# A change to a kernel

A Trainium2 kernel in raw Bass. Each change is traced through the code before it is run; then its result is given, and at the end why.

## The inputs

From the reference program:

~~~python
D_MODEL = 1024
BATCH = 1
SEQ = 512
DEPTH = 1
N_META = 16
BLOCK_Q = 128
EPS = 1e-6
NEG_INF = -1e30
SSM_WIDTH = D_MODEL // 2
SSM_GROUP = 16
SSM_GROUPS = SSM_WIDTH // SSM_GROUP
SSM_STATE = 64
DT_MIN = 1e-3
DT_MAX = 1e-1
ATT_HEADS = 4
QK_DIM = 64
V_DIM = 2 * QK_DIM
ATT_WIDTH = ATT_HEADS * V_DIM
QK_COLS = ATT_HEADS * 2 * QK_DIM
IN_COLS = SSM_WIDTH + 2 * QK_COLS + ATT_WIDTH + 2 * D_MODEL
SPLITS = (SSM_WIDTH,
          SSM_WIDTH + QK_COLS,
          SSM_WIDTH + 2 * QK_COLS,
          SSM_WIDTH + 2 * QK_COLS + ATT_WIDTH,
          SSM_WIDTH + 2 * QK_COLS + ATT_WIDTH + D_MODEL)
D_FF = ((8 * D_MODEL // 3 + 127) // 128) * 128
CONV_W = 3
DEPTH_2 = 2
GLA_HEADS = 4
GLA_DK = D_MODEL // 2 // GLA_HEADS
GLA_DV = D_MODEL // GLA_HEADS
GLA_GATE_RANK = 16
GLA_TAU = 16.0
GLA_CHUNK = 64
NSA_HEADS = 16
NSA_GROUPS = 4
NSA_HPG = NSA_HEADS // NSA_GROUPS
NSA_HEAD_DIM = D_MODEL // NSA_HEADS
CMP_BLOCK = 32
CMP_STRIDE = 16
CMP_HIDDEN = 256
SLC_BLOCK = 64
def setup_inputs(seed=0):
    out = dict(first_inputs(seed))
    for name, value in second_inputs(seed + 1).items():
        if name != "x":
            out[name + "_2"] = value
    return out
def setup_inputs(seed=0):
    import zlib
    import numpy as np
    out = dict(_drawn_inputs(seed))
    spreads = {}
    factors = {'ssm_a_re': 200.0,
     'ssm_glu_b': 8.0,
     'conv_b': 3.193,
     'gla_norm_g_2': 3.464,
     'nsa_cmp_pe_2': 3.792,
     'ssm_a_im': 10.739,
     'ssm_log_dt': 2.73,
     'ssm_b_re': 11.721,
     'ssm_b_im': 19.061,
     'ssm_c_re': 11.363,
     'ssm_c_im': 14.065}
    for name, (base, spread) in spreads.items():
        noise = np.random.default_rng([zlib.crc32(name.encode()), seed]).standard_normal(out[name].shape)
        drawn = base * np.exp(spread * noise) if base else spread * noise
        out[name] = __import__('jax').numpy.asarray(drawn.astype(out[name].dtype))
    for name, factor in factors.items():
        out[name] = (out[name] * factor).astype(out[name].dtype)
    return out
~~~

## The kernel

This version passes the check below. Parts that the changes do not touch are left out, as marked.

~~~python
from contextlib import ExitStack, contextmanager
import itertools
import math
import numpy as np
import concourse.bass as bass
from concourse import mybir
F32 = mybir.dt.float32
I32 = mybir.dt.int32
U32 = mybir.dt.uint32
F32R = mybir.dt.float32r
ALU = mybir.AluOpType
ACT = mybir.ActivationFunctionType
AX = mybir.AxisListType
P = 128
D = 1024
KD = D // P
SEQ = 512
META = 16
T1 = SEQ + META
HALF = T1 // 2
TT = SEQ // P
# ... lines 22 to 32 left out
NH = 16
NG = 4
NCMP = 31
# ... lines 36 to 48 left out
    half = np.zeros((P, P), np.float32)
# ... lines 50 to 81 left out
    swap = np.zeros((P, P), np.float32)
# ... lines 83 to 98 left out
        at, out = 0, {}
# ... lines 100 to 125 left out
    def slot(self, n):
        return self.ring[:, n % RING, :]
    def retire(self, n, ins):
        ins.then_inc(self.used, 1)
        self.n_used += 1
        self.free[n] = (self.used, self.n_used)
    def retired_by(self, n, sem, value):
        self.free[n] = (sem, value)
# ... lines 134 to 143 left out
    def arrived(self, pe, n):
        pe.wait_ge(self.landed[n % RING], self.target[n])
class Split:
    def __init__(self, W, nc, ws, slabs, sizes, hi_done, lo_done, read_by):
        self.W, self.nc, self.ws, self.slabs, self.sizes = W, nc, ws, slabs, sizes
        self.hi_done, self.lo_done, self.read_by, self.slots = hi_done, lo_done, read_by, ws.shape[1]
# ... lines 150 to 164 left out
THREE = ((0, 0), (0, 1), (1, 0))
def slab_view(k, w):
    return lambda s: s[:, 0:k * w].rearrange("p (k w) -> p k w", k=k)
# ... lines 168 to 179 left out
class Program:
    def __init__(self, nc, A, places1, places2, root):
        self.nc, self.A, self.p1, self.p2, self.root, self.stage_sems = nc, A, places1, places2, root, []
        self.ps = root.enter_context(nc.psum_tensor("ps", [P, 8, 512], F32))
        self.ring = self.sb(root, "ring", [P, RING, 2048])
        self.ident = self.sb(root, "ident", [P, P])
# ... lines 186 to 192 left out
        self.W = Weights(self.ring, self.sems("slab_landed", *range(RING)), self.sem("slab_used"))
# ... lines 194 to 198 left out
        self.W.held = self.n_moe[0][NGRP * EG][0]
# ... lines 200 to 207 left out
        self.W.free = {n: None for n in self.W.free}
# ... lines 209 to 212 left out
    def sems(self, tag, *names):
        return [self.sem(f"{tag}_{x}") for x in names]
    def sb(self, ctx, name, shape, dt=F32):
        return ctx.enter_context(self.nc.sbuf_tensor(name, shape, dt))
# ... lines 217 to 231 left out
        for it in range(len(units) + 2):
# ... lines 233 to 274 left out
        self.n_cmp = [self.cmp_slabs(A["nsa_w_cmp_k1_2"][0]), self.cmp_slabs(A["nsa_w_cmp_v1_2"][0])]
# ... lines 276 to 279 left out
        for bank, a, b in spans:
# ... lines 281 to 285 left out
    def fm_product3(self, w, col, x, out, done, m=P):
        n = x[0].shape[1]
        for k in range(n):
            for a, b in THREE:
                ins = self.nc.tensor.matmul(out, w[a][:, k, col:col + m], x[b][:, k].bitcast(F32R),
                                            start=(k == 0 and a == b), stop=(k == n - 1 and a == 1))
        return ins.then_inc(done, 1)
# ... lines 293 to 309 left out
    def tm_product(self, pe, slabs, lhsT, done, before=0, bank_free=None):
# ... lines 311 to 362 left out
    def norm_stage(self, tag, tiles, src, dst, dstT, kind, gam, bet, eps, loads=(), to_dram=None, dstT_lo=None):
        nc, ps, W = self.nc, self.ps, self.W
# ... lines 365 to 471 left out
    def residual(self, link, t, new, centred, scale=ALPHA):
        st, y = self.lst, self.h[:, t, :].rearrange("p (a c) -> p a c", a=2)
        link(self.nc.vector.scalar_tensor_tensor(y, y, scale, new, ALU.mult, ALU.add, accum_out=st[:, 3, t:t + 1]))
# ... lines 475 to 482 left out
    def front_stage(self, m):
        nc, ps, W, A, h = self.nc, self.ps, self.W, self.A, self.h
        with self.new_stage() as ctx:
# ... lines 486 to 686 left out
            def _(act):
# ... lines 688 to 709 left out
                for what, i in moves:
                    if what in "pmt":
                        c = turn[what, i]
                        b = 2 * (c % 2)
                        src = ps[:, b:b + 2, 0:HALF]
# ... lines 715 to 825 left out
            def _(dve):
# ... lines 827 to 831 left out
                def reduce_by(x, parts):
                    src = x
                    for c in parts:
                        link(V.scalar_tensor_tensor(pv["r"], pv["kf"], -c, src, ALU.mult, ALU.add))
                        src = pv["r"]
# ... lines 837 to 1049 left out
    def attend_stage(self, m):
        nc, ps, W = self.nc, self.ps, self.W
# ... lines 1052 to 1054 left out
        N = len(units)
# ... lines 1056 to 1060 left out
        with self.new_stage() as ctx:
# ... lines 1062 to 1067 left out
            m_done, s_done, s_read, maxed, exped, w_done, t_done, t_out, o_done, o_out, own = self.sems(
# ... lines 1069 to 1073 left out
            def _(pe):
                def attention(it):
# ... lines 1076 to 1094 left out
                    if 0 <= u < N:
# ... lines 1096 to 1100 left out
                        for b in range(i + 1):
                            n, c0 = KT[b]
                            to = ps[0:n, 2, 0:nq] if b == 0 else ps[:, 3, P * (b - 1):P * (b - 1) + nq]
# ... lines 1104 to 1224 left out
    def mix_stage(self, m):
        nc, ps, W, A, h = self.nc, self.ps, self.W, self.A, self.h
        with self.new_stage() as ctx:
# ... lines 1228 to 1230 left out
            pr_done, o_done = m["pr_done"], m["o_done"]
            yh, yl = sb(ctx, "mx_yh", [P, 4, T1]), sb(ctx, "mx_yl", [P, 4, T1])
            r, sg = m["qkT"][:, 0:4], m["qkT"][:, 4:6]
            mean128, gb, sub, loads, loaded = m["mean128"], m["gb"], m["sub"], m["mx_loads"], m["mx_loaded"]
# ... lines 1235 to 1409 left out
    def ffn_stage(self, hT, hlo, gT):
        nc, ps, W, A, h = self.nc, self.ps, self.W, self.A, self.h
        with self.new_stage() as ctx:
# ... lines 1413 to 1417 left out
            loaded, w_split, a_done, a_out, b_done, c_done, ge_done, g_done, own = self.sems(
# ... lines 1419 to 1499 left out
    def ffn_down_stage(self, gT):
        nc, ps, W, h = self.nc, self.ps, self.W, self.h
        with self.new_stage() as ctx:
            ws, xs = self.split_buffers(ctx, "fd")
            split_done, split_used, o_done, o_out, own = self.sems("fd", "split_done", "split_used", "o_done", "o_out", "own")
# ... lines 1505 to 1519 left out
    def first_block(self, stop=None):
        A, sb = self.A, self.sb
        with ExitStack() as ctx:
            with ExitStack() as mid:
                flat = self.h[:].rearrange("p t d -> p (t d)")
# ... lines 1525 to 1527 left out
                with ExitStack() as at:
# ... lines 1529 to 1533 left out
                    turn = {x: c for c, x in enumerate(mix_turns())}
                    read = [(m["proj_done"], f["p", 2 * i + 1] + 1) for i in range(6)] + [(m["proj_done"], f["t", 5 * j + 4] + 1) for j in range(2)]
# ... lines 1536 to 1560 left out
    def gla_project(self, m):
        nc, ps, W, A, h = self.nc, self.ps, self.W, self.A, self.h
        with self.new_stage() as ctx:
# ... lines 1564 to 1579 left out
            loaded, start, qk_done, qk_out, low_done, low_out, z_done, z_out, e_done, cs_done, eb_done, dd_done, et_done, \
                v_read, v_done, v_out, r_done, r_out, hi_done, lo_done, e_free, own, actown, kt_done, kt_out, s_done, s_out, kv_done, st_done, \
                o_done, o_out, sq_done, sq_sum, mean_done, mean_out, rs, o_ready, oh_done, ol_done, go_read, y_done, y_out = self.sems(
# ... lines 1583 to 1592 left out
            bank = (5, 6, 7, 0, 1, 2, 3, 4)
            units = [(hd, p) for hd in range(GH) for p in range(4)]
            N = len(units)
# ... lines 1596 to 1599 left out
            centred, zeroed = self.sems("gl", "centred", "zeroed")
# ... lines 1601 to 1903 left out
    def moe_stage(self, tag, units, next_held, xT, yb, first, ln_loads):
        nc, ps, W, A, h = self.nc, self.ps, self.W, self.A, self.h
        with self.new_stage() as ctx:
# ... lines 1907 to 1927 left out
            slot = sb(ctx, tag + "_slot", [P, TT], U32)
# ... lines 1929 to 1940 left out
            normed, turned, evac, rs, rh_done, rl_done, hot, xp_done, xp_out, gate_done, gw_done, aown = self.sems(
# ... lines 1942 to 1944 left out
            hot_done, hot_out, yh_out, yl_out, back_done, centred = self.sems(
# ... lines 1946 to 2397 left out
            def _(sp):
                for to, frm in loads:
                    sp.dma_start(to, frm).then_inc(loaded, 16)
# ... lines 2401 to 2405 left out
    def second_block(self, out, stop=None):
        A, sb = self.A, self.sb
        with ExitStack() as ctx:
            xT = sb(ctx, "xT", [P, KD, SEQ])
# ... lines 2410 to 2431 left out
            self.nsa(xT, gb, ln_loads(1, 0))
            if stop == "nsa":
                return
            self.moe_stage("m1", self.n_moe[1], None, xT, gb, False, ln_loads(1, 1))
            self.norm_stage("l3", TILES2, h, h, None, "summed", g, b, LN_EPS, to_dram=out[0])
    def nsa(self, xT, gb, next_loads):
        sb = self.sb
        m = {"xT": xT, "gb": gb, "ln_loads": next_loads}
        with ExitStack() as at:
# ... lines 2441 to 2447 stand in the diff
                self.nsa_project(m)
            m["vc"] = sb(at, "nvc", [P, NG, 256])
            m["pcT"] = sb(at, "npcT", [P, TT, NG, P])
# ... lines 2451 to 2453 left out
    def nsa_project(self, m):
        nc, ps, W, A = self.nc, self.ps, self.W, self.A
        with self.new_stage() as ctx:
            sb = self.sb
            x, kd = (m["xh"], m["xl"]), m["kd"]
            raw, t2 = (m["gb"][:, i].rearrange("p (a c) -> p a c", a=2) for i in range(2))
            cos, sin = self.h[:, TT, 0:SEQ], self.h[:, TT, SEQ:2 * SEQ]
            swap = sb(ctx, "np_swap", [P, P])
# ... lines 2462 to 2470 stand in the diff
            flat = [(self.n_nkv[j], i, (j, i)) for j in range(2) for i in range(2)]
            rope2 = [(self.n_nkv[2 + j], i, ("k", j, i)) for j in range(2) for i in range(2)]
            tiles = [("rope", *x) for x in rope] + [("flat", *x) for x in flat] + [("rope", *x) for x in rope2]
            NT = len(tiles)
            nrope = [sum(t[0] == "rope" for t in tiles[:i]) for i in range(NT + 1)]
            S = Split(W, nc, ws, self.n_nq + self.n_nkv + [self.n_gate] + self.n_nv, [2048] * 8 + [KD * 48] + [2048] * 2,
                      hi_done, lo_done, [(pr_done, 2 * i + 2) for i in range(8)] + [(g_done, 1)])
            block = ctx.enter_context(nc.Block())
            @block.tensor
            def _(pe):
                for it in range(NT + 1):
                    if it < NT:
                        kind, n, i, what = tiles[it]
                        w = S.both(pe, it // 2, slab_view(KD, 256))
                        if it >= 4:
                            r = nrope[it - 3]
                            if r:
                                pe.wait_ge(raw_out, r)
                            if it - 3 - r:
                                pe.wait_ge(kc_out, it - 3 - r)
                        self.fm_product3(w, i * P, x, ps[:, it % 4, :], pr_done)
                    u = it - 1
                    if u >= 0 and tiles[u][0] == "rope":
                        r = nrope[u]
                        if r == 0:
                            pe.wait_ge(loaded, 16 * len(loads))
                        pe.wait_ge(raw_out, r + 1)
                        if r >= 2:
                            pe.wait_ge(rope_done, r - 1)
# ... lines 2500 to 2514 stand in the diff
                            for a, b in THREE:
                                ins = nc.tensor.matmul(ps[:, (7, 0, 1, 2)[t], 256 * j:256 * j + 256],
                                                       x[a][:, k, P * t:P * (t + 1)].bitcast(F32R), w[b][:, k, :],
                                                       start=(k == 0 and a == b), stop=(k == KD - 1 and a == 1))
                    ins.then_inc(v_done, 1)
            @block.scalar
            def _(act):
                S.hi(act, 0)
                S.hi(act, 1)
                for it, (kind, n, i, what) in enumerate(tiles):
                    if kind == "rope":
                        r = nrope[it]
                        act.wait_ge(pr_done, it + 1)
                        if r >= 2:
                            act.wait_ge(cosd, r - 1)
                            act.wait_ge(sw_done, r - 1)
                        nc.scalar.copy(raw[:, r % 2], ps[:, it % 4, :]).then_inc(raw_out, 1)
                    if i:
# ... lines 2533 to 2540 stand in the diff
            def _(dve):
                link = Chain(dve, own)
# ... lines 2543 to 2545 left out
                dve.wait_ge(loaded, 16 * len(loads))
                for it, (kind, n, i, what) in enumerate(tiles):
                    if i:
                        S.lo(dve, it // 2 + 2)
                    if kind == "flat":
                        dve.wait_ge(pr_done, it + 1)
                        src = ps[:, it % 4, :].rearrange("p (n t e) -> p e n t", t=8, e=2)
# ... lines 2553 to 2559 stand in the diff
                                else:
                                    link(ins)
# ... lines 2562 to 2564 left out
                    scale = 0.125 if what[0] == "q" else 1.0
                    dve.wait_ge(raw_out, r + 1)
                    if r:
                        dve.wait_ge(rope_done, r)
                    V.scalar_tensor_tensor(t2[:, 0], raw[:, s], scale, cos[:], ALU.mult, ALU.mult).then_inc(cosd, 1)
                    dve.wait_ge(sw_done, r + 1)
                    link(V.scalar_tensor_tensor(t2[:, 1], ps[:, 4 + s, :], scale, sin[:], ALU.mult, ALU.mult))
                    dve.wait_ge(cosd, r + 1)
                    if what[0] == "q":
                        V.tensor_tensor(m["qT"][:, what[1], :], t2[:, 0], t2[:, 1], ALU.add).then_inc(rope_done, 1)
                    else:
                        for g in range(2):
                            q = slice(64 * g, 64 * g + 64)
                            ins = V.tensor_tensor(kd[q, what[1], 2 * what[2] + g, :], t2[q, 0], t2[q, 1], ALU.add)
                            if g:
                                ins.then_inc(rope_done, 1)
# ... lines 2581 to 2584 left out
            def _(pool):
                for to, frm in loads:
                    pool.dma_start(to, frm).then_inc(loaded, 16)
            @block.sync
            def _(sp):
                W.send(sp)
                for kv in range(2):
                    sp.wait_ge(kc_out, 2 * kv + 2)
# ... lines 2593 to 2600 stand in the diff
                        for g in range(2):
# ... lines 2602 to 2614 stand in the diff
            raw = sb(ctx, "cm_raw", [P, C4])
# ... lines 2616 to 2623 stand in the diff
                     (cs[:, 0:NCMP], self.const(2, "coscmp")), (cs[:, NCMP:2 * NCMP], self.const(2, "sincmp")),
                     (swap[:], self.const(2, "swap"))]
# ... lines 2626 to 2667 stand in the diff
                act.wait_ge(v_done, 1)
                for hh in range(4):
                    r = slice(32 * hh, 32 * hh + 32)
                    nc.scalar.copy(m["vc"][r, :, 64 * hh:64 * hh + 64], ps[r, 5, 0:256].rearrange("p (g d) -> p g d", g=NG))\
                        .then_inc(v_out, 1)
            @block.gpsimd
            def _(pool):
                nc.gpsimd.memset(h1v[:], 0.0).then_inc(zeroed, 1)
                nc.gpsimd.memset(m["vc"][:], 0.0).then_inc(zeroed, 1)
            @block.vector
            def _(dve):
                link = Chain(dve, own)
# ... lines 2680 to 2688 stand in the diff
                    else:
                        link(ins)
                dve.wait_ge(k_out, 1)
                def by4(x):
                    return x.rearrange("p (g n) -> p g n", g=4)
                def table(i):
                    return cs[:, i * NCMP:(i + 1) * NCMP].unsqueeze(1).broadcast_to([P, 4, NCMP])
                link(V.tensor_tensor(t1[:], by4(raw[:]), table(0), ALU.mult))
                dve.wait_ge(sw_done, 1)
                link(V.tensor_tensor(m["kcT"][:], by4(ps[:, 6, 0:C4]), table(1), ALU.mult))
                link(V.tensor_tensor(m["kcT"][:], m["kcT"][:], t1[:], ALU.add))
# ... lines 2700 to 2702 left out
    def nsa_attention(self, m):
        nc, ps, W = self.nc, self.ps, self.W
        with self.new_stage() as ctx:
            sb = self.sb
            qT, kd, vsw, gates, vc, pcT, kcT = m["qT"], m["kd"], m["vsw"], m["gates"], m["vc"], m["pcT"], m["kcT"]
            pc = [x.rearrange("p (h n) -> p h n", n=32) for y in (m["xT"][:, 6:8].rearrange("p a c -> p (a c)"), self.h[:, TT, :])
                  for x in (y[:, 0:512], y[:, 512:1024])]
            cst = sb(ctx, "na_cst", [P, TT, 3, NH])
            cmask = sb(ctx, "na_cmask", [P, TT, NCMP])
            anyb = sb(ctx, "na_any", [P, TT])
            loads = [(cmask[:], self.const(2, "cmpmask").rearrange("p (t n) -> p t n", t=TT)), (anyb[:], self.const(2, "cmpany"))]
            p = m["xT"][:, 0:6].rearrange("p (s e) c -> p s e c", e=2)
            pT = m["gb"][:].rearrange("p s (e c) -> p s e c", e=2)
            oh, ol = (sb(ctx, "na_" + n, [P, KD, SEQ]) for n in ("oh", "ol"))
            ws = sb(ctx, "na_ws", [P, 2, 2, 2048])
            st = sb(ctx, "na_st", [P, 4, 8])
            causal = sb(ctx, "na_causal", [P, P])
            cb, ib = (sb(ctx, "na_" + n, [P, P], mybir.dt.bfloat16) for n in ("cb", "ib"))
            loaded, masked, s_done, maxed, exped, scaled, t_done, t_out, pv_done, hi_out, lo_out, \
                hi_done, lo_done, w_read, y_done, centred, own = self.sems(
                    "na", "loaded", "masked", "s_done", "maxed", "exped", "scaled", "t_done", "t_out",
                    "pv_done", "hi_out", "lo_out", "hi_done", "lo_done", "w_read", "y_done", "centred", "own")
            c_loaded, c_zeroed, c_scored, c_read, c_shifted, c_exped, c_scaled, c_turned, c_out = self.sems(
                "nc", "loaded", "zeroed", "scored", "read", "shifted", "exped", "scaled", "turned", "out")
            units = [(u, j, i) for u in range(NH // 2) for j in range(2) for i in (3, 2, 1, 0)]
            N, PAIR = len(units), 8
            S = Split(W, nc, ws, self.n_no, [2048] * 4, hi_done, lo_done, [(w_read, q + 1) for q in range(4)])
            self.n_ln += 1
            block = ctx.enter_context(nc.Block())
            def banks_free(pe):
                def free(t):
                    if t == 0:
                        pe.wait_ge(exped, 2 * N)
                        pe.wait_ge(lo_out, KD - 1)
                    elif t == 2:
                        pe.wait_ge(t_out, 2 * N)
                    elif t == 3:
                        pe.wait_ge(lo_out, KD)
# ... lines 2741 to 2754 stand in the diff
                        u, j, i = units[it]
                        nk = P * (i + 1)
                        if it >= 2:
                            pe.wait_ge(exped, 2 * (it - 1))
                        for e in range(2):
                            r = slice(64 * e, 64 * e + 64)
                            nc.tensor.matmul(ps[:, 2 * (it % 2) + e, 0:nk], qT[r, u, P * i:P * (i + 1)],
                                             kd[r, j, u // 2, 0:nk], start=True, stop=False)
                        for e in range(2):
# ... lines 2764 to 2771 stand in the diff
                            pe.wait_ge(scaled, 2 * n + e + 1)
                            if n:
                                pe.wait_ge(t_out, 2 * n + e - 1)
                            for b in range(i + 1):
                                ins = nc.tensor.transpose(ps[:, 4 + e, P * b:P * (b + 1)], p[:, n % 3, e, P * b:P * (b + 1)],
                                                          self.ident[:])
                            ins.then_inc(t_done, 1)
                    n = it - 4
                    if n >= 0:
                        u, j, i = units[n]
                        bank = 6 + u % 2
                        if n == PAIR:
                            pe.wait_ge(c_out, TT)
                        if n % PAIR == 0 and u >= 2:
                            pe.wait_ge(lo_out, u - 1)
                        pe.wait_ge(t_out, 2 * n + 2)
                        c = 256 * j + 64 * (u // 2)
                        for b in range(i + 1):
                            for e in range(2):
                                ins = nc.tensor.matmul(ps[64 * e:64 * e + 64, bank, P * i:P * (i + 1)], vsw[:, b, c:c + 64],
                                                       pT[:, n % 2, e, P * b:P * (b + 1)], start=(n % PAIR == 0 and b == 0), stop=False)
                        if n % PAIR == PAIR - 1:
                            if u == 0:
                                pe.wait_ge(c_out, TT)
# ... lines 2796 to 2806 stand in the diff
                        ins.then_inc(c_turned, 1)
                self.tm_product3(pe, S, 0, 4, (oh, ol), w_read, y_done, banks_free(pe))
            @block.scalar
            def _(act):
                for to, frm in loads:
                    act.dma_start(to, frm).then_inc(c_loaded, 16)
                act.dma_start(causal[:], self.const(2, "causal")).then_inc(loaded, 16)
                for it in range(N + 6):
                    n = it - 3
                    if 0 <= n < N:
                        nk = P * (units[n][2] + 1)
                        if n >= 2:
                            act.wait_ge(pv_done, n - 1)
                        for e in range(2):
                            act.wait_ge(t_done, 2 * n + e + 1)
                            nc.scalar.copy(pT[:, n % 2, e, 0:nk], ps[:, 4 + e, 0:nk]).then_inc(t_out, 1)
                    if it < N:
                        i, s = units[it][2], it % 2
                        nk = P * (i + 1)
                        act.wait_ge(maxed, it + 1)
# ... lines 2827 to 2838 stand in the diff
                    if n >= 0 and n % PAIR == PAIR - 1:
                        u = n // PAIR
                        act.wait_ge(pv_done, n + 1)
                        nc.scalar.copy(oh[:, u].bitcast(F32R), ps[:, 6 + u % 2, :]).then_inc(hi_out, 1)
                    if it in (20, 36):
                        S.hi(act, it // 16 - 1)
                S.hi(act, 2)
                S.hi(act, 3)
                act.preload_act_table_set("natural_log_exp_and_others")
                self.squares(act, qT[:, 0:2].rearrange("p a c -> p (a c)"), centred)
            @block.vector
            def _(dve):
                link = Chain(dve, own)
                V = nc.vector
                V.tensor_copy(ib[:], self.ident[:]).then_inc(masked, 1)
                dve.wait_ge(loaded, 16)
# ... lines 2855 to 2871 stand in the diff
                    if it < N:
                        i = units[it][2]
                        s, nk = it % 2, P * (i + 1)
                        dve.wait_ge(s_done, it + 1)
                        V.tensor_reduce(st[:, it % 4, 0:2], ps[:, 2 * s:2 * s + 2, 0:nk], AX.X, ALU.max, negate=True)\
                            .then_inc(maxed, 1)
                    n = it - 1
                    if 0 <= n < N:
                        u, j, i = units[n]
                        q, nk = st[:, n % 4], P * (i + 1)
                        dve.wait_ge(exped, 2 * n + 2)
                        link(V.reciprocal(q[:, 4:6], q[:, 2:4]))
                        link(V.tensor_tensor(q[:, 6:8], q[:, 4:6],
                                             gates[:, i, 6 * u:6 * u + 6].rearrange("p (e c) -> p c e", c=3)[:, 1 + j], ALU.mult))
                        for e in range(2):
                            x = p[:, n % 3, e, 0:nk]
                            V.tensor_scalar(x, x, q[:, 6 + e:7 + e], None, ALU.mult).then_inc(scaled, 1)
# ... lines 2889 to 2898 stand in the diff
                        link(V.reduce_sum(cst[:, i, 1], x, AX.X))
                        link(V.reciprocal(cst[:, i, 1], cst[:, i, 1]))
                        link(V.tensor_tensor(cst[:, i, 2], cst[:, i, 1], g4[:, i, :, 0], ALU.mult))
                        V.tensor_tensor(x, x, cst[:, i, 2].unsqueeze(2).broadcast_to([P, NH, NCMP]), ALU.mult).then_inc(c_scaled, 1)
                    n = it - 6
                    if n >= 0 and n % PAIR == PAIR - 1:
                        u = n // PAIR
                        dve.wait_ge(hi_out, u + 1)
                        V.tensor_tensor(ol[:, u].bitcast(F32R), ps[:, 6 + u % 2, :], oh[:, u], ALU.subtract).then_inc(lo_out, 1)
                    if it in (22, 38):
                        S.lo(dve, it // 16 - 1)
                S.lo(dve, 2)
                S.lo(dve, 3)
                for t in range(TT):
                    dve.wait_ge(y_done, t + 1)
                    self.residual(link, t, ps[:, 2 * t:2 * t + 2, :], centred)
            @block.gpsimd
            def _(pool):
                for i in range(TT):
                    nc.gpsimd.memset(pc[i], 0.0).then_inc(c_zeroed, 1)
                pool.wait_ge(pv_done, N)
                for to, frm in m["ln_loads"]:
                    pool.dma_start(to, frm).then_inc(self.ln_in, 16)
# ... lines 2922 to 2955 left out
~~~

## The check

Each version is built for the chip and then run in the instruction-level simulator with its race detector on. The run must end, and the outputs must be finite and agree with the reference within bounds. A version can fail by a data race, a semaphore race, a deadlock, NaN or inf, wrong values, a read of memory that it has not written, or a refusal by the build. The simulator fills memory that was never written with NaN and refuses most reads of bytes that still belong to an earlier tile.

## Change 1, to the kernel above

~~~diff
--- before.py
+++ after.py
@@ -2441,7 +2441,8 @@
             m.update({"qT": sb(at, "nqT", [P, KD, SEQ]), "kd": sb(at, "nkd", [P, 2, NG, SEQ]),
                       "vsw": sb(at, "nvsw", [P, TT, 512]), "gates": sb(at, "ngates", [P, TT, 48]),
                       "kcT": sb(at, "nkcT", [P, NG, NCMP])})
-            m["kpair"] = xT[:].rearrange("p (a b c) (g n) -> p a b (c g) n", a=2, b=2, g=2)
+            flat = xT[:].rearrange("p k c -> p (k c)")
+            m["kpair"] = [[flat[:, 1024 * (2 * kv + 1 - q):] for q in range(2)] for kv in range(2)]
             with ExitStack() as cc:
                 m.update({"o": sb(cc, "no_o", [P, TT, D]), "xh": sb(cc, "nxh", [P, KD, SEQ]), "xl": sb(cc, "nxl", [P, KD, SEQ])})
                 self.norm_stage("l1", TILES2, self.h, self.h, m["xh"], "summed", gb[:, 0], gb[:, 1], LN_EPS, dstT_lo=m["xl"])
@@ -2462,9 +2463,10 @@
             pe_ = sb(ctx, "np_pe", [P, 32])
             kc = m["o"][:].rearrange("p (a b) (c d n) -> p a b c d n", a=2, c=2, d=2)
             ws = sb(ctx, "np_ws", [P, 2, 2, 2048])
-            loaded, pr_done, raw_out, sw_done, rope_done, kc_out, dup, paired, own, cosd, g_done, v_done, v_out, hi_done, lo_done = \
+            by_feature = m["vsw"][0:48, TT - 1, :]
+            loaded, pr_done, raw_out, sw_done, rope_done, kc_out, dup, paired, own, cosd, g_done, g_out, g_turned, v_done, v_out, hi_done, lo_done = \
                 self.sems("np", "loaded", "pr_done", "raw_out", "sw_done", "rope_done", "kc_out", "dup", "paired", "own", "cos_done",
-                          "g_done", "v_done", "v_out", "hi_done", "lo_done")
+                          "g_done", "g_out", "g_turned", "v_done", "v_out", "hi_done", "lo_done")
             loads = [(cos, self.const(2, "cos")), (sin, self.const(2, "sin")), (swap[:], self.const(2, "swap"))]
             loads += [(pe_[64 * g:64 * g + 64, :], A["nsa_cmp_pe_2"].rearrange("o t d -> d (o t)")) for g in range(2)]
             rope = [(self.n_nq[i // 2], i % 2, ("q", i)) for i in range(8)]
@@ -2500,15 +2502,14 @@
                         nc.tensor.matmul(ps[:, 4 + r % 2, :], swap[:], raw[:, r % 2], start=True, stop=True)\
                             .then_inc(sw_done, 1)
                 w = S.both(pe, 8, slab_view(KD, 48))
-                for t in range(TT):
-                    for k in range(KD):
-                        for a, b in THREE:
-                            ins = nc.tensor.matmul(ps[:, 6, 48 * t:48 * t + 48], x[a][:, k, P * t:P * (t + 1)].bitcast(F32R), w[b][:, k, :],
-                                                   start=(k == 0 and a == b), stop=(k == KD - 1 and a == 1))
-                ins.then_inc(g_done, 1)
+                self.fm_product3(w, 0, x, ps[0:48, 6, :], g_done, m=48)
                 for t in range(TT):
                     if t == 1:
                         pe.wait_ge(raw_out, 12)
+                        pe.wait_ge(g_out, 1)
+                        for i in range(TT):
+                            ins = nc.tensor.transpose(ps[:, 5, 48 * i:48 * i + 48], by_feature[:, P * i:P * (i + 1)], self.ident[0:48, 0:48])
+                        ins.then_inc(g_turned, 1)
                     for j in range(2):
                         w = S.both(pe, 9 + j, slab_view(KD, 256))
                         for k in range(KD):
@@ -2533,8 +2534,11 @@
                         S.hi(act, it // 2 + 2)
                 S.hi(act, 10)
                 act.wait_ge(g_done, 1)
-                nc.scalar.activation(m["gates"][:].rearrange("p t c -> p (t c)"), ps[:, 6, 0:48 * TT], ACT.Sigmoid)
+                nc.scalar.activation(by_feature, ps[0:48, 6, :], ACT.Sigmoid).then_inc(g_out, 1)
                 for t in range(TT):
+                    if t == 1:
+                        act.wait_ge(g_turned, 1)
+                        nc.scalar.copy(m["gates"][:].rearrange("p t c -> p (t c)"), ps[:, 5, 0:48 * TT])
                     act.wait_ge(v_done, t + 1)
                     nc.scalar.copy(m["vsw"][:, t, :], ps[:, (7, 0, 1, 2)[t], :]).then_inc(v_out, 1)
             @block.vector
@@ -2553,7 +2557,7 @@
                         for half in range(2):
                             for e in range(2):
                                 offs = pe_[:, 16 * half:16 * half + 16].rearrange("p (t e) -> p e t", e=2)[:, e]
-                                ins = V.tensor_tensor(kc[:, what[0], half, what[1], e, :].rearrange("p (n t) -> p n t", t=8),
+                                ins = V.tensor_tensor(kc[:, what[0], half, what[1], e, :].rearrange("p (t n) -> p n t", t=8),
                                                       src[:, e], offs.unsqueeze(1).broadcast_to([P, 32, 8]), ALU.add)
                                 if half and e:
                                     ins.then_inc(kc_out, 1)
@@ -2593,8 +2597,10 @@
                     for half in range(2):
                         for gp in range(2):
                             for e in range(2):
-                                to = m["kpair"][64 * e:64 * e + 64, kv, half].rearrange("p (u g) n -> p g u n", g=2)[:, gp]
-                                sp.dma_start(to, kc[64 * gp:64 * gp + 64, kv, half, :, e, :]).then_inc(paired, 16)
+                                for u in range(2):
+                                    to = m["kpair"][kv][half][64 * e:64 * e + 64, 0:1024].rearrange("p (t g n) -> p g t n", t=8, g=NG)
+                                    sp.dma_start(to[:, 2 * u + gp], kc[64 * gp:64 * gp + 64, kv, half, u, e, :]
+                                                 .rearrange("p (t n) -> p t n", t=8)).then_inc(paired, 16)
                 for j in range(2):
                     for i in range(2):
                         sp.wait_ge(rope_done, 8 + 2 * j + i + 1)
@@ -2602,13 +2608,14 @@
                             a, b = slice(64 * g, 64 * g + 64), slice(64 - 64 * g, 128 - 64 * g)
                             sp.dma_start(kd[b, j, 2 * i + g, :], kd[a, j, 2 * i + g, :]).then_inc(dup, 16)
                 sp.wait_ge(dup, 16 * 8)
-                sp.wait_ge(paired, 16 * 16)
+                sp.wait_ge(paired, 16 * 32)
     def nsa_compress(self, m):
         nc, ps, W, A = self.nc, self.ps, self.W, self.A
         with self.new_stage() as ctx:
             sb = self.sb
             C4 = NG * NCMP
-            h1 = sb(ctx, "cm_h1", [P, 2, 2, C4])
+            hs = sb(ctx, "cm_hs", [P, 2, 256])
+            h1 = sb(ctx, "cm_h1", [P, 2, C4])
             h1v = sb(ctx, "cm_h1v", [P, 2, NG, 4, 32])
             w2k = sb(ctx, "cm_w2k", [P, 2, P])
             w2v = sb(ctx, "cm_w2v", [P, 2, 64])
@@ -2616,8 +2623,9 @@
             t1 = sb(ctx, "cm_t1", [P, NG, NCMP])
             cs = sb(ctx, "cm_cs", [P, 2 * NCMP])
             swap = sb(ctx, "cm_swap", [P, P])
-            loaded, h_done, h_out, rep_done, k_done, k_out, sw_done, v_done, v_out, zeroed, own = self.sems(
-                "cm", "loaded", "h_done", "h_out", "rep_done", "k_done", "k_out", "sw_done", "v_done", "v_out", "zeroed", "own")
+            loaded, h_done, h_out, turned, h1_out, rep_done, k_done, k_out, sw_done, v_done, v_out, zeroed, own = self.sems(
+                "cm", "loaded", "h_done", "h_out", "turned", "h1_out", "rep_done", "k_done", "k_out", "sw_done", "v_done", "v_out",
+                "zeroed", "own")
             w2 = A["nsa_w_cmp_k2_2"][0].rearrange("(k p) d -> p k d", p=P)
             loads = [(w2k[:, :, 0:64], w2), (w2k[:, :, 64:128], w2),
                      (w2v[:], A["nsa_w_cmp_v2_2"][0].rearrange("(k p) d -> p k d", p=P)),
@@ -2626,42 +2634,53 @@
             block = ctx.enter_context(nc.Block())
             @block.tensor
             def _(pe):
-                for kv in range(2):
-                    for q in range(2):
-                        n = self.n_cmp[kv][q]
-                        W.arrived(pe, n)
-                        w = slab_view(8, 256)(W.slot(n))
-                        x = m["kpair"][:, kv, q].rearrange("p g (n t) -> p g n t", t=8)
-                        for k in range(8):
-                            for hd in range(2):
-                                ins = nc.tensor.matmul(ps[:, 2 * kv + hd, 0:C4], w[:, k, hd * P:(hd + 1) * P],
-                                                       x[:, :, q:q + NCMP, k], start=(q == 0 and k == 0),
-                                                       stop=(q == 1 and k == 7))
-                        if q == 0:
-                            W.retire(n, ins)
-                        else:
-                            ins.then_inc(h_done, 1)
-                            W.retired_by(n, h_done, kv + 1)
+                def hidden(kv, q):
+                    n = self.n_cmp[kv][q]
+                    W.arrived(pe, n)
+                    w = slab_view(8, 256)(W.slot(n))
+                    for k in range(8):
+                        ins = nc.tensor.matmul(ps[:, kv, 0:256], m["kpair"][kv][q][:, P * k + q:P * k + q + P], w[:, k, :],
+                                               start=(q == 0 and k == 0), stop=(q == 1 and k == 7))
+                    if q == 0:
+                        W.retire(n, ins)
+                    else:
+                        ins.then_inc(h_done, 1)
+                        W.retired_by(n, h_done, kv + 1)
+                def turn(kv):
+                    pe.wait_ge(h_out, kv + 1)
+                    for k in range(2):
+                        ins = nc.tensor.transpose(ps[:, 2 + kv, P * k:P * (k + 1)], hs[:, kv, P * k:P * (k + 1)], self.ident[:])
+                    ins.then_inc(turned, 1)
+                hidden(0, 0)
+                hidden(0, 1)
+                hidden(1, 0)
+                turn(0)
+                hidden(1, 1)
                 pe.wait_ge(loaded, 16 * len(loads))
-                pe.wait_ge(h_out, 1)
+                pe.wait_ge(h1_out, 1)
                 for k in range(2):
-                    ins = nc.tensor.matmul(ps[:, 4, 0:C4], w2k[:, k, :], h1[:, 0, k], start=(k == 0), stop=(k == 1))
+                    ins = nc.tensor.matmul(ps[:, 4, 0:C4], w2k[:, k, :], h1[:, k], start=(k == 0), stop=(k == 1))
                 ins.then_inc(k_done, 1)
+                turn(1)
+                pe.wait_ge(k_out, 1)
+                nc.tensor.matmul(ps[:, 6, 0:C4], swap[:], raw[:], start=True, stop=True).then_inc(sw_done, 1)
                 pe.wait_ge(rep_done, 1)
                 for g in range(NG):
                     for k in range(2):
                         ins = nc.tensor.matmul(ps[:, 5, 64 * g:64 * g + 64], h1v[:, k, g].rearrange("p h n -> p (h n)"),
                                                w2v[:, k, :], start=(k == 0), stop=(k == 1))
                 ins.then_inc(v_done, 1)
-                pe.wait_ge(k_out, 1)
-                nc.tensor.matmul(ps[:, 6, 0:C4], swap[:], raw[:], start=True, stop=True).then_inc(sw_done, 1)
             @block.scalar
             def _(act):
                 for to, frm in loads:
                     act.dma_start(to, frm).then_inc(loaded, 16)
-                for kv in range(2):
-                    act.wait_ge(h_done, kv + 1)
-                    nc.scalar.activation(h1[:, kv], ps[:, 2 * kv:2 * kv + 2, 0:C4], ACT.Silu).then_inc(h_out, 1)
+                act.wait_ge(h_done, 1)
+                nc.scalar.activation(hs[:, 0], ps[:, 0, 0:256], ACT.Silu).then_inc(h_out, 1)
+                act.wait_ge(turned, 1)
+                nc.scalar.copy(h1[:].rearrange("p k (g n) -> p (k g) n", g=NG),
+                               ps[:, 2, 0:256].rearrange("p (k n) -> p k n", n=32)[:, :, 0:NCMP]).then_inc(h1_out, 1)
+                act.wait_ge(h_done, 2)
+                nc.scalar.activation(hs[:, 1], ps[:, 1, 0:256], ACT.Silu).then_inc(h_out, 1)
                 act.wait_ge(k_done, 1)
                 nc.scalar.copy(raw[:], ps[:, 4, 0:C4]).then_inc(k_out, 1)
                 act.wait_ge(zeroed, 2)
@@ -2680,9 +2699,9 @@
                 V = nc.vector
                 dve.wait_ge(loaded, 16 * len(loads))
                 dve.wait_ge(zeroed, 2)
-                dve.wait_ge(h_out, 2)
+                dve.wait_ge(turned, 2)
                 for k in range(2):
-                    ins = V.tensor_copy(h1v[:, k, :, :, 0:NCMP], h1[:, 1, k].rearrange("p (g n) -> p g n", g=NG)
+                    ins = V.tensor_copy(h1v[:, k, :, :, 0:NCMP], ps[:, 3, P * k:P * (k + 1)].rearrange("p (g n) -> p g n", g=NG)[:, :, 0:NCMP]
                                         .unsqueeze(2).broadcast_to([P, NG, 4, NCMP]))
                     if k:
                         ins.then_inc(rep_done, 1)
@@ -2741,14 +2760,6 @@
                 return free
             @block.tensor
             def _(pe):
-                for i in range(TT):
-                    for hd in range(NH):
-                        r = slice(64 * (hd % 2), 64 * (hd % 2) + 64)
-                        c = 256 * (i % 2) + 32 * (hd // 2)
-                        ins = nc.tensor.matmul(ps[:, 4 + 2 * (i // 2) + hd % 2, c:c + NCMP], qT[r, hd // 2, P * i:P * (i + 1)],
-                                               kcT[r, hd // 4, :], start=True, stop=True)
-                    if i % 2:
-                        ins.then_inc(c_scored, 1)
                 pe.wait_ge(masked, 2)
                 for it in range(N + 4):
                     if it < N:
@@ -2764,8 +2775,6 @@
                             ins = nc.tensor.matmul(ps[:, 2 * (it % 2) + e, P * i:nk], ib[:], cb[:], start=False, stop=True)
                         ins.then_inc(s_done, 1)
                     n = it - 3
-                    if n == 0:
-                        pe.wait_ge(c_read, TT)
                     if 0 <= n < N:
                         i = units[n][2]
                         for e in range(2):
@@ -2796,11 +2805,23 @@
                             ins = nc.tensor.matmul(ps[:, bank, :], vc[:, u // 2, P * (u % 2):P * (u % 2) + P], pcT[:, :, u // 2, :],
                                                    start=False, stop=True)
                         ins.then_inc(pv_done, 1)
-                    if it >= 4 and it % 2 == 0 and it < 4 + 2 * TT:
-                        i = it // 2 - 2
+                    if it < 2 * TT:
+                        i, e = divmod(it, 2)
+                        if it >= 2 and e == 0:
+                            pe.wait_ge(c_read, i)
+                        r = slice(64 * e, 64 * e + 64)
+                        for u in range(NH // 2):
+                            ins = nc.tensor.matmul(ps[:, 7, 256 * e + 32 * u:256 * e + 32 * u + NCMP], qT[r, u, P * i:P * (i + 1)],
+                                                   kcT[r, u // 2, :], start=True, stop=True)
+                        if e:
+                            ins.then_inc(c_scored, 1)
+                    elif it < 3 * TT:
+                        i = it - 2 * TT
                         pe.wait_ge(c_scaled, i + 1)
                         if i:
                             pe.wait_ge(c_out, i)
+                        else:
+                            pe.wait_ge(c_read, TT)
                         for g in range(NG):
                             ins = nc.tensor.transpose(ps[:, 7, P * g:P * (g + 1)], pc[i][:, 4 * g:4 * g + 4, :].rearrange("p h n -> p (h n)"),
                                                       self.ident[:])
@@ -2827,12 +2848,12 @@
                         for e in range(2):
                             nc.scalar.activation(p[:, it % 3, e, 0:nk], ps[:, 2 * s + e, 0:nk], ACT.Exp, bias=st[:, it % 4, e:e + 1],
                                                  accum_out=st[:, it % 4, 2 + e:3 + e]).then_inc(exped, 1)
-                    if it % 2 and it < 2 * TT:
-                        i = it // 2
+                    if it >= 2 and it % 2 == 0 and it < 2 + 2 * TT:
+                        i = it // 2 - 1
                         act.wait_ge(c_shifted, i + 1)
                         nc.scalar.activation(pc[i][:, :, 0:NCMP], pc[i][:, :, 0:NCMP], ACT.Exp).then_inc(c_exped, 1)
-                    if it >= 5 and it % 2 and it < 5 + 2 * TT:
-                        i = it // 2 - 2
+                    if 2 * TT <= it < 3 * TT:
+                        i = it - 2 * TT
                         act.wait_ge(c_turned, i + 1)
                         nc.scalar.copy(pcT[:, i].rearrange("p g q -> p (g q)"), ps[:, 7, :]).then_inc(c_out, 1)
                     n = it - 5
@@ -2855,17 +2876,6 @@
                 V.tensor_copy(cb[:], causal[:]).then_inc(masked, 1)
                 link(V.memset(self.lst[:], 0.0))
                 dve.wait_ge(c_loaded, 16 * len(loads))
-                dve.wait_ge(c_zeroed, TT)
-                for i in range(TT):
-                    dve.wait_ge(c_scored, i // 2 + 1)
-                    for par in range(2):
-                        src = ps[:, 4 + 2 * (i // 2) + par, 256 * (i % 2):256 * (i % 2) + 256].rearrange("p (h n) -> p h n", n=32)
-                        ins = V.tensor_tensor(pc[i][:, :, 0:NCMP].rearrange("p (h a) n -> p a h n", a=2)[:, par], src[:, :, 0:NCMP],
-                                              cmask[:, i, :].unsqueeze(1).broadcast_to([P, NH // 2, NCMP]), ALU.add)
-                        if par:
-                            ins.then_inc(c_read, 1)
-                        else:
-                            link(ins)
                 g4 = gates[:].rearrange("p t (h c) -> p t h c", c=3)
                 link(V.tensor_tensor(g4[:, :, :, 0], g4[:, :, :, 0], anyb[:].unsqueeze(2).broadcast_to([P, TT, NH]), ALU.mult))
                 for it in range(N + 7):
@@ -2889,10 +2899,20 @@
                     if it % 2 and it < 2 * TT:
                         i = it // 2
                         x = pc[i][:, :, 0:NCMP]
+                        dve.wait_ge(c_zeroed, i + 1)
+                        dve.wait_ge(c_scored, i + 1)
+                        for e in range(2):
+                            src = ps[:, 7, 256 * e:256 * e + 256].rearrange("p (h n) -> p h n", n=32)
+                            ins = V.tensor_tensor(x.rearrange("p (h a) n -> p a h n", a=2)[:, e], src[:, :, 0:NCMP],
+                                                  cmask[:, i, :].unsqueeze(1).broadcast_to([P, NH // 2, NCMP]), ALU.add)
+                            if e:
+                                ins.then_inc(c_read, 1)
+                            else:
+                                link(ins)
                         dve.wait_ge(c_read, i + 1)
                         link(V.tensor_reduce(cst[:, i, 0], x, AX.X, ALU.max))
                         V.tensor_tensor(x, x, cst[:, i, 0].unsqueeze(2).broadcast_to([P, NH, NCMP]), ALU.subtract).then_inc(c_shifted, 1)
-                    if it >= 2 and it % 2 == 0 and it < 2 + 2 * TT:
+                    if it >= 3 and it % 2 and it < 3 + 2 * TT:
                         i = it // 2 - 1
                         x = pc[i][:, :, 0:NCMP]
                         dve.wait_ge(c_exped, i + 1)
~~~

### Trace

1. Hunks in order.
 - `nsa`: `m["kpair"]` becomes a 2x2 list of flat views of `xT`, starting at 1024*(2kv+1-q).
 - `nsa_project` names: adds `by_feature` (48 partitions of `vsw[.., 3, :]`), `g_out`, `g_turned`.
 - PE gate product: one `fm_product3` with m=48 into bank 6; four transposes into bank 5 at t == 1.
 - ACT: Sigmoid into `by_feature`, then a copy of bank 5 into `gates`.
 - DVE: `kc` is written in (t n) order.
 - SP: 32 pairing DMAs in place of 16.
 - `nsa_compress`: token-major hidden product in banks 0 and 1, `hs`, transposes in banks 2 and 3, smaller `h1`, semaphores `turned` and `h1_out`.
 - `nsa_attention`, PE: score prologue over banks 4 to 7 removed, `c_read` wait at n == 0 removed, scores at it 0..7 in bank 7, transposes at it 8..11.
 - ACT: compressed exp at it 2,4,6,8; `pcT` copies at it 8..11.
 - DVE: masking prologue moved into the loop; scaling at it 3,5,7,9.

2. kpair addressing. `flat` has 8*512 = 4096 columns. Starts are 1024, 0 for kv 0 and 3072, 2048 for kv 1 (q = 0, 1). Does the shifted read `P * k + q:P * k + q + P` run outside? For q=1, k=7 it covers 897..1024, and column 1024 is element 0 of the q=0 view of the same kv, which the DMAs write. It feeds only row g=3, n=31, which `[:, :, 0:NCMP]` discards. The other rows at n=31 take the next group's n=0, also discarded. No out-of-bounds read.

3. Pairing DMAs. `kc` writes [P, 32, 8] through "p (t n) -> p n t", the same shape as `src[:, e]`. The source is then [64, 8, 32], and `to[:, 2 * u + gp]` is [64, 8, 32]. The count is 2*2*2*2*2 = 32, matching `sp.wait_ge(paired, 16 * 32)`. The group is 2u+gp, as the old (u g) gave.

4. Gate product. lhsT is [128, 48], the moving operand [128, 512], the output [48, 512] in one bank; the three terms of `THREE` are symmetric in which operand is split. `g_done` goes up once, so `(g_done, 1)` in `S` still holds. ACT writes `by_feature` and raises `g_out`; PE waits for it before transposing [48, 128] with the 48x48 identity, giving 4*48 = 192 columns, the size of `gates`.

5. Is bank 5 free at t == 1? Rope r=11 puts its swap product in bank 5, and DVE reads it in the linked `t2[:, 1]` operation. `raw_out` 12 precedes that read, so it does not protect it. At t=0, j=1 PE passes `S.both(pe, 10, ..)`, needing slab 10's low half. Slab 9's low half is made at the top of it=15, ahead of that read, and slab 10 reuses the slot of slab 8, read before `g_done`. The line issuing slab 10's low half is left out; every printed `S.lo` stops at 9, so its natural place is after the loop, which would order the read. No fault is shown by the printed lines.

6. `vsw[0:48, 3]` reuse. The final copy into row 3 waits for `v_done` 4, and ACT already waited for `g_turned` 1. PE's t=1 waits for `g_out`, which ACT raises before it waits for `v_done` 1. No cycle there.

7. Compress order. PE: hidden(0,0), hidden(0,1), giving `h_done` 1; hidden(1,0); turn(0) waits `h_out` 1; hidden(1,1), giving `h_done` 2; `h1_out` 1; k product; turn(1) waits `h_out` 2; `k_out`; swap; `rep_done`; v. ACT: `h_done` 1, `turned` 1, `h1_out`, `h_done` 2, `h_out` 2, `k_done`, `k_out`. DVE waits `turned` 2 and then raises `rep_done`. Every wait has an earlier producer. Banks 0 to 6 each have one writer phase and a waited reader. `hs` adds 2048 bytes and `h1` loses 992, beside 48 KiB freed when `cc` closes.

8. Attention, scores in bank 7. At it=0 (i=0, e=0) eight products go to columns 0..255; at it=1 (e=1) to 256..511, then `c_scored` 1. Could the two row tiles collide, since the Trainium skill's PSUM page says different row tiles must not write one bank at the same time? Between them stands the `ib[:]`, `cb[:]` matmul, which uses all 128 rows, and MATMULs start and complete in program order. At it=2 PE waits `c_read` 1, which DVE raises at its it=1 after reading the bank; the middle trip it=4 waits `c_read` 2 from DVE's it=3. That closes.

9. Compressed softmax. DVE's it=1 gives `c_shifted` 1, ACT's it=2 gives `c_exped` 1, DVE's it=3 gives `c_scaled` 1; the last `c_scaled` is 4 at DVE's it=9. `c_zeroed` is waited at i+1. PE's it=2 `s_done` comes before its `c_read` wait, so DVE and ACT keep moving.

10. Transposes against the PV block. `elif it < 3 * TT` gives it=8,9,10,11 for i=0,1,2,3. Each raises `c_turned`, and ACT at the same it raises `c_out`. Who waits for all four? In the PV block, `n = it - 4`; at n=7 `n % PAIR == PAIR - 1` holds, units[7] is (0, 1, 0), so u=0, and PE executes `pe.wait_ge(c_out, TT)`, value 4. That is it = 11.

11. Order inside it=11. The PV block, ending in `ins.then_inc(pv_done, 1)`, stands before the new `if it < 2 * TT` / `elif`. On reaching the wait, PE has issued transposes i=0,1,2 only: `c_turned` is 3. ACT at it=11 needs `act.wait_ge(c_turned, i + 1)` with i=3, that is 4, before its fourth `c_out`. So `c_out` stops at 3 while PE waits for 4, and the fourth transpose stands behind that wait on the same queue. The old schedule placed i=3 at it=10, one trip ahead.

12. Can anything else raise `c_out`? Only the ACT copy into `pcT` does. The later `n == PAIR` wait at it=12 is never reached.

13. Weighing. The cycle between PE's `c_out` 4 and ACT's `c_turned` 4 at it=11 holds on every schedule. The earlier places, including bank 5 in step 5, show no fault. The forecast is that the run stops in `nsa_attention`.

Verdict before the run: it deadlocks (chance of passing: 3 in 100).

### Result

The version failed with a data race.

~~~text
PsumBankConflict: PSUM bank conflict (core 0): PE WRITE(ps) and the earlier PE WRITE(ps) both use PSUM bank 7, partitions 0-31, and nothing orders them: the earlier instruction is PE instruction #8206 and engine PE is only synchronized with PE instructions through #8194. PSUM collision: two Tensor Engine matmuls from different row tiles (stationary operands at SBUF partitions 0 and 64, tiling mode 64x128) write the same PSUM bank quadrant (partitions 0-127 and 0-127) without ordering. The PE array runs different row tiles of one tiling mode concurrently; on trn2 this is NRT error 1004 (PSUM_COLLISION) at 4 or more fp32 columns per matmul and silently wrong sums at 1-2 columns.
Prior Instruction I-14751 :  PE Matmult out=[dt.float32@ps_set+3808:[[4096, 128], [1, 31]]] in=[dt.float32@nkcT_set+93:[[124, 64], [1, 31]], dt.float32@nqT_set+3584:[[4096, 64], [1, 128]]] start_tensor_calc=True stop_tensor_calc=True tile_size=(64, 128) tile_position=(0, 0) 
Current Instruction I-14756 :  PE Matmult out=[dt.float32@ps_set+3840:[[4096, 128], [1, 31]]] in=[dt.float32@nkcT_set+7936:[[124, 64], [1, 31]], dt.float32@nqT_set+262144:[[4096, 64], [1, 128]]] start_tensor_calc=True stop_tensor_calc=True tile_size=(64, 128) tile_position=(64, 0) 
~~~

## Trying a fix

Prior `ps_set+3808` is bank 7, column 224: `e` 0, `u` 7 on `qT` rows 0-63. Current `ps_set+3840` is column 256: `e` 1, `u` 0 on rows 64-127. PE is synchronized only through #8194; trip 0 issued twelve matmuls, #8195 to #8206. The change's bank-7 score lines put both row tiles there without a wait. Program order, on which step 8 relied, does not suffice.

A repair can make PE wait for the first tile's completion. No second bank stays free through trips 0 to 7, so `c_scored` counts each half. The return from `e` 1 to 0 is ordered through `c_read`.

Steps 10 to 12 also hold: PE waits for `c_out` 4 at trip 11 before transpose 3. Transposes and copies must move one trip earlier.

~~~diff
--- before.py
+++ after.py
@@ -2808,5 +2808,7 @@
                     if it < 2 * TT:
                         i, e = divmod(it, 2)
-                        if it >= 2 and e == 0:
+                        if e:
+                            pe.wait_ge(c_scored, 2 * i + 1)
+                        elif i:
                             pe.wait_ge(c_read, i)
                         r = slice(64 * e, 64 * e + 64)
@@ -2814,8 +2816,7 @@
                             ins = nc.tensor.matmul(ps[:, 7, 256 * e + 32 * u:256 * e + 32 * u + NCMP], qT[r, u, P * i:P * (i + 1)],
                                                    kcT[r, u // 2, :], start=True, stop=True)
-                        if e:
-                            ins.then_inc(c_scored, 1)
-                    elif it < 3 * TT:
-                        i = it - 2 * TT
+                        ins.then_inc(c_scored, 1)
+                    if 2 * TT - 1 <= it < 3 * TT - 1:
+                        i = it - 2 * TT + 1
                         pe.wait_ge(c_scaled, i + 1)
                         if i:
@@ -2853,6 +2854,6 @@
                         act.wait_ge(c_shifted, i + 1)
                         nc.scalar.activation(pc[i][:, :, 0:NCMP], pc[i][:, :, 0:NCMP], ACT.Exp).then_inc(c_exped, 1)
-                    if 2 * TT <= it < 3 * TT:
-                        i = it - 2 * TT
+                    if 2 * TT - 1 <= it < 3 * TT - 1:
+                        i = it - 2 * TT + 1
                         act.wait_ge(c_turned, i + 1)
                         nc.scalar.copy(pcT[:, i].rearrange("p g q -> p (g q)"), ps[:, 7, :]).then_inc(c_out, 1)
@@ -2901,5 +2902,5 @@
                         x = pc[i][:, :, 0:NCMP]
                         dve.wait_ge(c_zeroed, i + 1)
-                        dve.wait_ge(c_scored, i + 1)
+                        dve.wait_ge(c_scored, 2 * i + 2)
                         for e in range(2):
                             src = ps[:, 7, 256 * e:256 * e + 256].rearrange("p (h n) -> p h n", n=32)
~~~

Each second half now waits for `c_scored` 2i+1, and DVE waits for 2i+2, so the row tiles are ordered and the counts agree. Transposes run at trips 7 to 10. At trip 7 `c_read` 4 needs only ACT's trip 6, and `c_scaled` 4 from DVE's trip 9 precedes the transpose at trip 10. `c_out` 4 then precedes the wait at trip 11. The remaining risk is wrong values from the new layouts, not yet compared; passing is likely. Chance of passing: 85 in 100.

The patched version passed the check.

The pass confirms that the added `c_scored` wait satisfies the checker and that the layouts give agreeing values; it was not run on a chip. It cures the fault, because PE now waits for the completion of the first row tile's last matmul. No run tested the earlier transposes alone.

"must move one trip earlier" is too strong: moving the `c_out` wait, with the product that it guards, behind the fourth transpose would also break the cycle. "needs only ACT's trip 6" omits `s_done` 8, `c_scored` 8 and `c_zeroed` 4.

## Why change 1 failed

By the Trainium skill's PSUM page, different row tiles must not write one bank at once, and software must synchronise them. Before the change, `4 + 2 * (i // 2) + hd % 2` gave the two parities different banks.

Chip harm is unclear: the skill measured error 1004 for two row tiles of one mode, while here full-height `ib[:]`, `cb[:]` products stand between.

The trace in hindsight. Step 8 asked the right question and closed it wrongly: "MATMULs start and complete in program order". The quoted premise is the page's own; the false step was to take it, with the `ib[:]`, `cb[:]` product, for the synchronisation between row tiles that the page leaves to software. The clue was in the removed prologue, whose bank index depended on `hd % 2`.

Steps 10 to 12 hold on recount, though no run showed that deadlock. The patched version lacks the cycle: the fourth transpose and the fourth copy into `pcT` both fall at it=10, before PE's wait for `c_out` 4 at it=11.

Step 13 ranked that deadlock first and found no fault earlier, but the race is met at it=1, ten trips before.

To carry over. When matmuls of different row tiles of one tiling mode (here with stationary operands that start at partitions 0 and 64) write the same PSUM bank quadrant, look for a wait or an explicit drain that covers the first tile's completion, or give each row tile its own bank; issue order, even with a full-height matmul between, did not count as order for the checker.
